# A change to a kernel

A Trainium2 kernel in Tile. Each change is traced through the code before it is run; then its result is given, and at the end why.

## The inputs

From the reference program:

~~~python
D_MODEL = 1024
BATCH = 1
SEQ = 256
DEPTH = 1
CTX_LEN = 256
GRID_W = 64
EPS = 1e-6
HG_HEADS = 4
HG_DK = 128
HG_DV = 128
HG_KDIM = HG_HEADS * HG_DK
HG_WIDTH = HG_HEADS * HG_DV
CHUNK = 32
HY_WIDTH = 512
HY_SHORT = 3
HY_EMB = 33
HY_FILTER_HIDDEN = 64
HY_FILTER_SCALE = 0.05
HY_DECAY_TARGET = 1e-2
HY_FAST_PCT = 0.3
HY_SLOW_PCT = 1.5
SPLIT_POINTS = (HG_KDIM, 2 * HG_KDIM, 3 * HG_KDIM, 3 * HG_KDIM + HG_WIDTH,
                3 * HG_KDIM + 2 * HG_WIDTH, 3 * HG_KDIM + 2 * HG_WIDTH + 3 * HY_WIDTH)
IN_WIDTH = 3 * HG_KDIM + 2 * HG_WIDTH + 3 * HY_WIDTH + 2 * D_MODEL
N_GROUPS = 4
EXPERTS_PER_GROUP = 8
TOP_K = 2
D_EXPERT = 512
F32 = jnp.float32
DEPTH_2 = 2
N_RET_HEADS = 4
RET_HEAD_DIM = 128
N_GLA_HEADS = 4
GLA_KEY_DIM = 64
GLA_VAL_DIM = 128
GLA_GATE_RANK = 16
GLA_GATE_NORM = 16.0
D_FF = 4 * D_MODEL
CHUNK_2 = 64
ROPE_BASE = 10000.0
LN2 = 0.6931471805599453
RET_W = N_RET_HEADS * RET_HEAD_DIM
GLA_K = N_GLA_HEADS * GLA_KEY_DIM
MIX_W = RET_W + GLA_V
def setup_inputs(seed=0):
    out = dict(first_inputs(seed))
    for name, value in second_inputs(seed + 1).items():
        if name != "x":
            out[name + "_2"] = value
    return out
def setup_inputs(seed=0):
    import zlib
    import numpy as np
    out = dict(_drawn_inputs(seed))
    spreads = {}
    factors = {'ctx': 8.0,
     'c_ctx': 8.0,
     'ada_b': 3.046,
     'norm1_g': 3.208,
     'hgrn_lb': 4.907,
     'hgrn_norm_g': 6.71,
     'hy_conv_b': 8.0,
     'hy_filt_b1': 3.816,
     'hy_filt_freq1': 5.273,
     'hy_filt_freq2': 6.138,
     'moe_router_g_b': 28.287,
     'moe_router_e_b': 24.729,
     'norm1_g_2': 4.085,
     'gla_gate_b_2': 3.722,
     'gla_norm_g_2': 8.0,
     'norm2_g_2': 4.344,
     'final_g_2': 2.712,
     'norm2_g': 2.979}
    for name, (base, spread) in spreads.items():
        noise = np.random.default_rng([zlib.crc32(name.encode()), seed]).standard_normal(out[name].shape)
        drawn = base * np.exp(spread * noise) if base else spread * noise
        out[name] = jnp.asarray(drawn.astype(out[name].dtype))
    for name, factor in factors.items():
        out[name] = (out[name] * factor).astype(out[name].dtype)
    return out
~~~

## The kernel

This version passes the check below. Parts that the changes do not touch are left out, as marked.

~~~python
import math
from contextlib import ExitStack
import numpy as np
import concourse.bass as bass
import concourse.tile as tile
from concourse import mybir
F32 = mybir.dt.float32
F32R = mybir.dt.float32r
I32 = mybir.dt.int32
AF = mybir.ActivationFunctionType
OP = mybir.AluOpType
AX = mybir.AxisListType
PSUM = bass.MemoryType.PSUM
P = 128
D = 1024
T = 256
# ... lines 17 to 19 left out
def _consts():
    if CONSTS:
        return CONSTS
# ... lines 23 to 29 stand in the diff
    omega = (1.0 / (f32(10000.0) ** (np.arange(256, dtype=f32) / f32(256)))).astype(f32)
    def emb(pos):
        a = (pos[:, None] * omega[None, :]).astype(f32).astype(f64)
        return np.concatenate([np.sin(a), np.cos(a)], -1)
    CONSTS["k_pos"] = np.concatenate(
        [chan(emb(np.arange(T // 64, dtype=f32))), chan(emb(np.arange(64, dtype=f32)))], 1).astype(f32)
    same = (p[:, None] // 32) == (p[None, :] // 32)
    mf = same & (p[:, None] <= p[None, :])
    mb = same & (p[:, None] >= p[None, :])
    t = np.arange(T)
    rf = np.tile((t % 32 != 0)[None], (P, 1))
    rb = np.tile((t % 32 != 31)[None], (P, 1))
    CONSTS["k_hg"] = np.concatenate([mf, mb, rf, rb, (p[:, None] // 32) == np.arange(4)[None]], 1).astype(f32)
    n = np.arange(T, dtype=f64)
    th = 2.0 * math.pi * (np.outer(n, n) % 512) / 512.0
# ... lines 45 to 48 left out
    G = np.concatenate([w[:, None] * np.cos(th), -2.0 * np.sin(th)], 0) / 512.0
# ... lines 50 to 52 left out
    CONSTS["k_dft"] = np.concatenate([Fp, Gp], 1).astype(f32)
    tl = np.linspace(0.0, 1.0, T, dtype=f32)[:, None]
    ang = (f32(2.0 * math.pi) * np.arange(T, dtype=f32) / f32(T))[:, None] * \
        np.linspace(1e-4, 15, 16, dtype=f32)[None, :]
    a = ang.astype(f32).astype(f64)
    CONSTS["k_z"] = np.ascontiguousarray(np.concatenate([tl, np.cos(a), -np.sin(a)], -1).astype(f32).T)
    deltas = np.abs(np.linspace(math.log(1e-2) / 1.5, math.log(1e-2) / 0.3, 512, dtype=f32))
    win = np.exp((-tl * deltas).astype(f32).astype(f64))
# ... lines 61 to 67 stand in the diff
    tt = np.arange(512)
    rs = np.where((p < 64)[:, None], (tt % 64 != 0)[None], (tt % 64 != 63)[None])
# ... lines 70 to 72 left out
    inv = (f32(10000.0) ** (-np.arange(32, dtype=f32) / f32(32))).astype(f32)
    pos = np.stack([r, col])
    ang = (pos[p // 64][:, :] * inv[p % 32][:, None]).astype(f32).astype(f64)
    cos = np.cos(ang)
    sin = np.sin(ang) * np.where(p % 64 < 32, -1.0, 1.0)[:, None]
    s = np.arange(T).reshape(2, P).T
# ... lines 79 to 90 left out
class Pool:
    def __init__(self, pool, bufs, same=()):
        self.pool, self.bufs, self.same = pool, bufs, dict(same)
    def tile(self, shape, dtype, tag=None, name=None):
        tag = self.same.get(tag or name, tag or name)
        return self.pool.tile(list(shape), dtype, tag=tag, name=name, bufs=self.bufs.get(tag, 1))
class K:
    def __init__(self, nc, tc, I, out, cap=64, dbg=None):
        self.nc, self.tc, self.I, self.out = nc, tc, I, out
        self.cap = cap
        self.nraw, self.nsplit, self.wx = 0, 0, None
        self.bg, self.hold, self.norm, self.sums = [], None, None, {}
        self.dbg = dbg or {}
        self.es = ExitStack()
# ... lines 105 to 110 stand in the diff
        nc_.scalar.dma_start(self.kres, I["k_res"])
        self.ident = self.kres[:, 0:128]
        self.hot = self.kres[:, 128:160]
        self.ones = self.cp.tile([P, 256], F32, name="ones")
        nc_.vector.memset(self.ones, 1.0)
        self.onec = self.ones[:, 0:1]
        self.epsc = self.cp.tile([P, 1], F32, name="epsc")
        nc_.vector.memset(self.epsc, EPS)
        self.xT = self.cp.tile([P, 8, T], F32, name="xT")
        self.par = self.cp.tile([P, 3, P], F32, name="par")
    def dump(self, name, ap):
        if name in self.dbg:
            self.nc.sync.dma_start(self.dbg[name], ap)
    def mm(self, shape=(P, 512), name="mm"):
        return self.ps.tile(list(shape), F32, tag="mm", bufs=3, name=name)
    def tr(self, shape=(P, 512), name="tr"):
        return self.ps.tile(list(shape), F32, tag="tr", bufs=2, name=name)
    def at(self, shape=(P, 512), name="at"):
        return self.ps.tile(list(shape), F32, tag="at", bufs=3, name=name)
    def raw(self, ap, pool=None, tag="raw"):
        k, c = ap.shape[1], ap.shape[2]
        if pool is None:
            self.nraw += 1
            pool = self.wp if self.wx is None or self.nraw % 5 % 2 == 0 else self.wx
        t = pool.tile([P, 2048], F32, tag=tag, name="raw")
        v = t[:, :k * c].rearrange("p (k c) -> p k c", c=c)
        self.nc.sync.dma_start(v, ap)
        return v
    def tick(self):
        while self.bg:
            try:
                if self.hold is None:
                    next(self.bg[0])
                else:
                    with self.tc.issue_after(self.hold):
                        self.hold = None
                        next(self.bg[0])
                return
            except StopIteration:
                self.bg.pop(0)
# ... lines 151 to 159 left out
        hi = pool.tile([P, 2048], F32R, tag="whi", name="whi")
# ... lines 161 to 166 left out
    def split_act(self, hi, lo, src, eng="act"):
        a = self.nc.scalar.copy(hi, src) if eng == "act" else self.nc.vector.tensor_copy(hi, src)
        return a.ins, self.nc.vector.tensor_tensor(lo, src, hi, op=OP.subtract).ins
    def mm3(self, out, ah, al, bh, bl, first, last):
        mt = self.nc.tensor.matmul
        mt(out, ah, bh, start=first, stop=False)
        mt(out, ah, bl, start=False, stop=False)
        mt(out, al, bh, start=False, stop=last)
    def param_pack(self, i, rows, pool, eng):
        nc = self.nc
        n = sum(r for _, r in rows)
# ... lines 178 to 181 left out
        for j, (ap, r) in enumerate(rows):
            (eng, self.nc.sync)[j % 2].dma_start(t[o:o + r], ap)
            o += r
# ... lines 185 to 199 stand in the diff
                if q == 0:
                    yield
            row = pool.tile([2, 512], F32, name="adarow2")
            nc.scalar.copy(row, pt[:2])
            p2 = self.tr((P, 4, 128))
            for j in range(4):
                nc.tensor.transpose(p2[:, j, :2], row[:, j * P:(j + 1) * P], self.ident[:2, :2])
            nc.vector.tensor_copy(m.rearrange("p (i j) -> p j i", i=2)[:, 4 * c:4 * c + 4], p2[:, :, :2])
            yield
        fin(m)
    def ada(self, pool, w, col0, svecs, fin, tag="acc", src=()):
# ... lines 211 to 213 left out
        for c in range(2):
# ... lines 215 to 233 left out
            row = pool.tile([8, P], F32, tag="adarow", name="adarow")
# ... lines 235 to 242 left out
    def rstd(self, out, ss, n):
        nc = self.nc
        self.sqrt = nc.scalar.activation(out, ss, AF.Sqrt, bias=self.epsc[:out.shape[0]], scale=1.0 / n).ins
        nc.vector.reciprocal(out, out)
    def stats(self, pool, src, n):
        nc = self.nc
        ss = self.mm()
# ... lines 250 to 253 left out
        r = pool.tile([P, T], F32, tag="rstd", name="rstd")
        self.rstd(r[:, :n], ss[:, :n], D)
        return r
    def square(self, pool, ps, x, k, scale=1.0):
# ... lines 258 to 270 left out
    def rows(self, pool, cols):
        nc = self.nc
        cd = pool.tile([P, T], F32, tag="sq", name="cd")
        for a in range(2):
            self.cd = nc.vector.tensor_scalar(cd[:, a * P:(a + 1) * P], self.ident, cols[:, a:a + 1], None,
                                              op0=OP.mult).ins
        pt = self.at()
        nc.tensor.matmul(pt[:, :T], self.ones[:, :P], cd, start=True, stop=True)
        return pt[:, :T]
    def rstd_rows(self, pool, ss):
        cs = self.cols = pool.tile([P, 2], F32, tag="cs", name="cs")
        self.rstd(cs, ss, D)
        return self.rows(pool, cs)
    def norm_mod(self, pool, src, A, B, hi=None, lo=None, h32=None, r=None, ks=range(8)):
        nc = self.nc
        if r is None:
            r = self.stats(pool, src, T)
        for k in ks:
            t = pool.tile([P, T], F32, tag="nt", name="nt")
            nc.vector.scalar_tensor_tensor(t, src[:, k], A[:, k:k + 1], r, op0=OP.mult, op1=OP.mult)
            if h32 is not None:
                nc.scalar.activation(h32[:, k], t, AF.Identity, bias=B[:, k:k + 1])
                continue
            self.act = nc.scalar.activation(hi[:, k], t, AF.Identity, bias=B[:, k:k + 1]).ins
            self.hold = nc.vector.scalar_tensor_tensor(lo[:, k], t, B[:, k:k + 1], hi[:, k].bitcast(F32),
                                                       op0=OP.add, op1=OP.subtract).ins
# ... lines 297 to 318 left out
def params_c(s, pool):
    nc, I = s.nc, s.I
    r = lambda ap: ap.rearrange("(r p) -> r p", p=P)
    row = pool.tile([P, P], F32, tag="adarow", name="crow")
    nc.scalar.dma_start(row[0:8], r(I["c"][0]))
    nc.sync.dma_start(row[8:16], r(I["c_ctx"]))
    pt = s.tr()
# ... lines 326 to 329 left out
    nc, I = s.nc, s.I
# ... lines 331 to 341 left out
def params(s, pool):
    nc, I = s.nc, s.I
# ... lines 344 to 351 left out
    s.sc2 = s.cp.tile([P, 16], F32, name="sc2")
# ... lines 353 to 358 left out
def fin_shift(s, m, off, bias, name):
    nc = s.nc
    t = s.cp.tile([P, 8], F32, tag=name, name=name)
    nc.vector.tensor_tensor(t, m[:, off:off + 8], bias, op=OP.add)
    return t
def fin_scale(s, m, off, bias, g, name):
    nc = s.nc
    t = s.cp.tile([P, 8], F32, tag=name, name=name)
    nc.vector.tensor_tensor(t, m[:, off:off + 8], bias, op=OP.add)
    nc.vector.scalar_tensor_tensor(t, t, 1.0, g, op0=OP.add, op1=OP.mult)
# ... lines 369 to 375 stand in the diff
    z = pool.tile([64, T], F32, tag="nt", name="fz")
# ... lines 377 to 381 left out
    w3 = pool.tile([64, 1024], F32, tag="b4", name="fw3")
    nc.scalar.dma_start(w3, I["hy_filt_w3"][0])
    fb = pool.tile([64, 4], F32, name="fb")
    for i, n in enumerate(("hy_filt_b1", "hy_filt_freq1", "hy_filt_b2", "hy_filt_freq2")):
        nc.scalar.dma_start(fb[:, i:i + 1], I[n].rearrange("o f -> f o"))
    win = pool.tile([P, 2, 512], F32, tag="b4", name="win")
# ... lines 388 to 403 left out
    h1 = pool.tile([64, T], F32, tag="nt", name="fh1")
# ... lines 405 to 407 left out
    h2 = pool.tile([64, T], F32, tag="nt", name="fh2")
# ... lines 409 to 411 left out
    hp = pool.tile([P, 2, 512], F32, tag="b4", name="hp")
# ... lines 413 to 424 left out
    for f in range(4):
# ... lines 426 to 429 left out
        nc.scalar.copy(kf[:, f], pk)
    pk = s.tr()
    for a in range(2):
        nc.tensor.matmul(pk[:1], s.F[:, a, 256:257], hp[:, a], start=a == 0, stop=a == 1)
    nc.scalar.copy(kf[:1, 2], pk[:1])
    s.kf = kf
    s.dump("kf", kf)
def block1_mixer(s):
    nc, tc, I = s.nc, s.tc, s.I
    mt = nc.tensor.matmul
    with tc.tile_pool(name="p1", bufs=1) as pool_:
        pool = Pool(pool_, {"b8": 5, "b4": 3, "s4": 4, "t2": 6, "sq": 3,
# ... lines 442 to 449 stand in the diff
        params_c(s, pool)
# ... lines 451 to 458 left out
        def fin1(m):
            md["A"] = fin_scale(s, m, 0, s.adab[:, 8:16], s.n1g, "mA")
            md["Ac"] = fin_scale(s, m, 8, s.adab[:, 8:16], s.n1g, "mAc")
        both = [s.ada(pool, ada, 0, [sx, s.sc[:, 8:16]], fin0, "s4", (s.wp, "wlo")), s.ada_pe(pool, ada, 1024, s.sc, fin1)]
# ... lines 463 to 476 left out
        s.to_T(tx, s.xT, pos=pos)
# ... lines 478 to 481 left out
        for a0 in (2, 0):
            for c, (wh, wl) in enumerate(wv):
                pv = [s.mm(), s.at()]
                for k in range(8):
                    for a in range(2):
                        sl = slice((a0 + a) * P, (a0 + a + 1) * P)
# ... lines 488 to 533 left out
        pieces = s.ada_pe(pool, I["ada_w_2"][0], 0, s.sc2, fin0)
        def proj(c0, n, act=None):
# ... lines 536 to 552 left out
        osb = pool.tile([P, 2, 4, P], F32, tag="b4", name="osb")
# ... lines 554 to 557 left out
        def t2(name):
            return pool.tile([P, 2, T], F32, tag="t2", name=name)
        def t2v(name):
            return pool.tile([P, 4, P], F32, tag="t2", name=name)
        def hg_pair(hp):
# ... lines 563 to 573 left out
            for j in range(2):
# ... lines 575 to 607 left out
                b4 = b.rearrange("p d (c u) -> p d c u", u=32)
# ... lines 609 to 645 left out
                qm, km = t2("qm"), t2("km")
# ... lines 647 to 686 left out
        uv = pool.tile([P, 4, T], F32, tag="b4", name="uv")
# ... lines 688 to 691 left out
        uvt = pool.tile([P, 2, 512], F32, tag="b4", name="uvt")
# ... lines 693 to 698 left out
        for f in range(2):
            pr, pi = s.at(name="pr"), s.at(name="pi")
# ... lines 701 to 717 left out
        yb = pool.tile([P, 4, T], F32, tag="b4", name="yb")
# ... lines 719 to 727 left out
        for _ in pieces:
            pass
        s.wr = s.cp.tile([P, 8, 36], F32, name="wr")
# ... lines 731 to 734 left out
        s.rb = s.cp.tile([P, 36], F32, name="rb")
# ... lines 736 to 738 left out
        for ch in range(2):
            ux = conv(1024, ch)
            sl = slice(2 * ch, 2 * ch + 2)
# ... lines 742 to 746 left out
        ya = pool.tile([P, 2, 4, P], F32, tag="b4", name="ya")
        for c in range(2):
            wh, wl = s.split(w_in[:, :, 2048 + 256 * c:2304 + 256 * c])
            pg = s.mm((P, 2, 256))
# ... lines 751 to 764 left out
        s.dump("ya", ya)
        yaT = b8([P, 2, 4, T], F32R, name="yaT")
        for a in range(2):
            pt = s.tr((P, 4, P))
            for h in range(4):
                nc.tensor.transpose(pt[:, h], ya[:, a, h], s.ident)
            s.split_act(yaT[:, 0, :, a * P:(a + 1) * P], yaT[:, 1, :, a * P:(a + 1) * P], pt)
# ... lines 772 to 774 left out
        for half in range(2):
            ga = [None, None]
            gb = [None, None]
            for i in range(2):
# ... lines 779 to 785 stand in the diff
                    pt = s.mm((P, 2, T))
                    for j in range(2):
# ... lines 788 to 791 left out
                    nc.vector.tensor_tensor(gt[i], gt[i], pt, op=OP.mult)
            for i in range(2):
# ... lines 794 to 799 stand in the diff
        nc.vector.tensor_tensor(wb, s.wr, s.B2.unsqueeze(2).broadcast_to([P, 8, 36]), op=OP.mult)
        ws = pool.tile([P, 36], F32, tag="sqo", name="ws")
        nc.vector.tensor_reduce(ws, wb.rearrange("p k e -> p e k"), axis=AX.X, op=OP.add)
        pt = s.tr()
# ... lines 804 to 811 stand in the diff
            for j in range(2):
                for k in range(8):
                    s.mm3(pt[:, j], wh[:, k, j * P:(j + 1) * P], wl[:, k, j * P:(j + 1) * P], mh[:, k], ml[:, k],
                          k == 0, k == 7)
            for j in range(2):
                n = 2 * c + j
# ... lines 818 to 826 stand in the diff
    mt = nc.tensor.matmul
    CAP = s.cap
    with tc.tile_pool(name="pm", bufs=1) as pool_:
        pool = Pool(pool_, {"xg": 2, "raw": 2, "selT": 2, "selP": 2,
                            "glo": 2, "hT": 2, "ws": 2, "sq": 4}, {"nt": "sq", "adarow2": "glo"})
# ... lines 832 to 858 stand in the diff
            return ap.broadcast_to([P, 2, n])
        def iob(n):
            return io8[:, :n].unsqueeze(1).broadcast_to([P, 2, n])
        def first_max(x, n, name):
# ... lines 863 to 872 stand in the diff
        eg = small("eg", 4)
        nc.vector.tensor_tensor(eg, gl, bc(gm, 4), op=OP.subtract)
        egx = nc.scalar.activation(eg, eg, AF.Exp).ins
# ... lines 876 to 879 left out
        el = L[:, :, 4:36].rearrange("p a (g e) -> p a g e", e=8)
        ogb = og.unsqueeze(3).broadcast_to([P, 2, 4, 8])
# ... lines 882 to 886 left out
        nc.vector.scalar_tensor_tensor(e8b, o1, -BIG, e8, op0=OP.mult, op1=OP.add)
# ... lines 888 to 894 stand in the diff
        nc.vector.tensor_tensor(w1, w1, ptg, op=OP.mult)
        nc.vector.tensor_tensor(w2, w1, dd, op=OP.mult)
        ce, so = small("ce", 8), small("so", 8)
        nc.vector.tensor_tensor(so, o1, o2, op=OP.add)
        nc.vector.tensor_tensor(ce, o1, bc(w1, 8), op=OP.mult)
        nc.vector.tensor_tensor(o2, o2, bc(w2, 8), op=OP.mult)
# ... lines 901 to 903 left out
        nc.vector.tensor_tensor(comb, ogb, ce.unsqueeze(2).broadcast_to([P, 2, 4, 8]), op=OP.mult)
        nc.vector.tensor_tensor(sele, ogb, so.unsqueeze(2).broadcast_to([P, 2, 4, 8]), op=OP.mult)
# ... lines 906 to 918 stand in the diff
        mx = pool.tile([P, 1], F32, name="mx")
        nc.vector.tensor_reduce(mx, pc[:, :32], axis=AX.X, op=OP.max)
# ... lines 921 to 931 stand in the diff
        wgv = I["moe_w_gate"][0].rearrange("g e (k p) f -> (g e) p k f", p=P)
        wuv = I["moe_w_up"][0].rearrange("g e (k p) f -> (g e) p k f", p=P)
        wdv = I["moe_w_down"][0].rearrange("g e (k p) d -> (g e) p k d", p=P)
# ... lines 935 to 940 stand in the diff
                ob = pool.tile([P, 2, P], F32, tag="hT", name="ob")
                cr = pool.tile([P, T], F32, name="cr", tag="nt")
                pt = s.tr()
                for a in range(2):
                    nc.vector.tensor_scalar(ob[:, a], s.ones[:, :P], ov[:, a], None, op0=OP.mult)
                    mt(pt[:, a * P:(a + 1) * P], ob[:, a], s.ident, start=True, stop=True)
                nc.vector.tensor_copy(cr, pt[:, :T])
                hid = pool.tile([P, 4, T], F32, tag="yl", name="hid")
                for i, w in enumerate((wgv, wuv)):
                    v = pool.tile([P, 8, 512], F32, tag="yh", name="wfall")
                    nc.sync.dma_start(v, w[bass.ds(e, 1)].rearrange("o p k f -> p (o k) f"))
                    for f in range(0, 4, 2):
                        pg = s.mm((P, 2, T))
                        for j in range(2):
                            for k in range(8):
                                mt(pg[:, j], v[:, k, (f + j) * P:(f + j + 1) * P], h32[:, k],
                                   start=k == 0, stop=k == 7)
                        if i == 0:
                            nc.scalar.activation(hid[:, f:f + 2], pg, AF.Silu)
                        else:
                            nc.vector.tensor_tensor(hid[:, f:f + 2], hid[:, f:f + 2], pg, op=OP.mult)
                nc.vector.tensor_tensor(hid, hid, cr.unsqueeze(1).broadcast_to([P, 4, T]), op=OP.mult)
                v = pool.tile([P, 4, D], F32, tag="yh", name="wfall")
                nc.sync.dma_start(v, wdv[bass.ds(e, 1)].rearrange("o p k d -> p (o k) d"))
                for c in range(2):
                    for n in range(0, 4, 2):
                        pd = s.mm((P, 2, T))
                        for j in range(2):
                            for k in range(4):
                                mt(pd[:, j], v[:, k, 512 * c + (n + j) * P:512 * c + (n + j + 1) * P], hid[:, k], start=k == 0, stop=k == 3)
                        for j in range(2):
                            m = 4 * c + n + j
                            nc.vector.scalar_tensor_tensor(s.xT[:, m], pd[:, j], s.gt2[:, m:m + 1], s.xT[:, m],
                                                           op0=OP.mult, op1=OP.add)
# ... lines 975 to 977 left out
        yh = pool.tile([P, 4, D], F32R, name="yh")
        yl = pool.tile([P, 2, D], F32R, name="yl")
        quads = {}
        todo = []
        def step():
            if todo:
                todo.pop(0)()
        def dispatch(qd):
            sel = pool.tile([P, 2, 4, 128], F32R, tag="sel", name="sel")
            for a in range(2):
                for i in range(4):
                    s.hold = nc.vector.tensor_scalar(sel[:, a, i], io64, rank[:, a, 4 * qd + i:4 * qd + i + 1], None,
                                                     op0=OP.is_equal).ins
# ... lines 991 to 997 stand in the diff
            quads[qd] = (xg, selT, selP, ws)
            def gather(k):
                px = s.at((P, 2, 4, 64))
                for i, tk in enumerate((th, tl)):
                    for a in range(2):
                        mt(px[:, i], tk[:, a, k * P:(k + 1) * P], sel[:, a, :, :64], start=a == 0, stop=a == 1)
                nc.scalar.copy(xg[:, k].rearrange("p e h j -> p h e j"), px)
            def back(i):
                e = 4 * qd + i
                pt = s.tr((P, 2, 256))
# ... lines 1008 to 1011 left out
                h0 = 64 * (i % 2)
# ... lines 1013 to 1019 left out
            if qd == 0:
# ... lines 1021 to 1024 left out
        def gate_up(e):
            xg, _, _, ws = quads[e // 4]
            i = e % 4
            halves = []
            for m, w in enumerate((wgv, wuv)):
                pg = s.mm()
                for c in range(2):
                    if m == 1 and c == 1 and e % 4 > 0:
                        v = s.raw(w[e][:, 4:8])
                        for k in range(4, 8):
                            x = xg[:, k, i].rearrange("p h j -> p (h j)")
                            mt(pg, x.bitcast(F32), v[:, k - 4], start=False, stop=k == 7)
                        continue
                    if pre:
                        with tc.issue_after(s.hold):
                            wh, wl = s.split(None, pre.pop(0))
                    else:
                        wh, wl = s.split(w[e][:, 4 * c:4 * c + 4])
                    for kk in range(4):
                        k = 4 * c + kk
                        x = xg[:, k, i].rearrange("p h j -> p (h j)")
                        mt(pg, x, wh[:, kk], start=k == 0, stop=False)
                        mt(pg, x, wl[:, kk], start=False, stop=k == 7)
                    step()
                g = pool.tile([64, 512], F32, tag="glo", name="glo")
                nc.scalar.copy(g, pg[64:])
                nc.vector.tensor_tensor(g, g, pg[:64], op=OP.add)
                halves.append(g)
            g, u = halves
            silu = nc.scalar.activation(g, g, AF.Silu).ins
            if e == 31:
                with tc.issue_after(silu):
# ... lines 1057 to 1064 left out
        def down(e, hT):
            i = e % 4
            h0 = 64 * (i % 2)
            for c in range(2):
                wh, wl = s.split(wdv[e][:, :, 512 * c:512 * c + 512])
                pd = s.mm()
# ... lines 1071 to 1074 left out
                sl = slice(512 * c, 512 * c + 512)
                nc.scalar.copy(yh[:, i, sl], pd)
                nc.vector.tensor_tensor(yl[h0:h0 + 64, i // 2, sl], pd[:64], yh[:64, i, sl], op=OP.subtract)
        def combine(qd):
            _, selT, selP, _ = quads.pop(qd)
            def part(c):
                po = s.at((P, 2, T))
                for j in range(2):
                    sl = slice((c + j) * P, (c + j + 1) * P)
# ... lines 1084 to 1099 left out
            def last(c):
                part(c)
                if c in ahead:
                    with tc.issue_after(s.act), tc.issue_after(s.hold):
                        s.vg2.append(s.split(w2[:, :, 2560 + 256 * len(s.vg2):2816 + 256 * len(s.vg2)]))
            return [lambda c=c: (last if qd == 7 else part)(c) for c in range(0, 8, 2)]
        w2 = I["w_in_2"][0].rearrange("(k p) c -> p k c", p=P)
        s.vg2, ahead = [], (4,)
        ss = []
        def context():
            s.ctx2 = s.raw(I["ctx_2"][0].rearrange("(a p) d -> p a d", p=P))
            cs = pool.tile([P, 2], F32, name="cs")
            for a in range(2):
                nc.scalar.activation(pool.tile([P, D], F32, tag="sel", name="csq"), s.ctx2[:, a], AF.Square,
                                     accum_out=cs[:, a:a + 1])
# ... lines 1115 to 1120 stand in the diff
            if e < 32:
                if e % 4 == 2 and e < 28:
                    todo += dispatch(e // 4 + 1)
                hTs[e] = gate_up(e)
            if e > 0:
                down(e - 1, hTs.pop(e - 1))
# ... lines 1127 to 1129 left out
                if e % 4 == 0:
                    todo += combine(e // 4 - 1)
                    step()
        while todo:
            step()
        c12 = s.cp.tile([P, 2], F32, name="c12")
# ... lines 1136 to 1139 left out
        nc.scalar.activation(c12, c12, AF.Sqrt, scale=1.0 / D)
# ... lines 1141 to 1144 left out
        s.hold = None
        s.dump("x2", s.xT)
def block2(s):
    nc, tc, I = s.nc, s.tc, s.I
    mt = nc.tensor.matmul
    with tc.tile_pool(name="pb", bufs=1) as pool_:
        pool = Pool(pool_, {"b8": 5, "t2": 12, "nt": 3, "sx": 2, "rm": 1, "etot": 2, "st": 4},
                    {"sq": "t2", "acc": "b8"})
# ... lines 1153 to 1161 left out
        def t2(name, shape=None):
            return pool.tile(shape or [P, 512], F32, tag="t2", name=name)
        def b8(shape, dt=F32, name="b8"):
# ... lines 1165 to 1176 stand in the diff
        with tc.issue_after(normed):
            r1 = s.rows(pool, s.c1)
            for k in range(8):
                nc.vector.scalar_tensor_tensor(s.xT[:, k], s.xT[:, k], s.fng[:, k:k + 1], r1, op0=OP.mult, op1=OP.mult)
        s.dump("xb1", s.xT)
        def gla_params(l):
            gng = pool.tile([P, P], F32, name="gng")
            nc.scalar.dma_start(gng, I["gla_norm_g_2"][l:l + 1].broadcast_to([P, P]))
# ... lines 1185 to 1195 left out
        for l in range(2):
            need = l == 0
            NT = 4 if need else 2
            TW = 512 if need else T
# ... lines 1200 to 1206 left out
            def fin(i):
                c0 = bias[:, 8 * i:8 * i + 8]
# ... lines 1209 to 1226 left out
            def proj_t(c0, tiles, sink):
                wh, wl = s.split(w_in[:, :, c0:c0 + 256])
                s.tick()
                for a0 in range(0, tiles, 2):
                    pt = s.mm((P, 2, 256))
                    for a in range(2):
                        sl = slice((a0 + a) * P, (a0 + a + 1) * P)
# ... lines 1234 to 1236 left out
            def values(c0, name, order=(0, 2)):
# ... lines 1238 to 1242 left out
                for a0 in order:
# ... lines 1244 to 1246 left out
                    for c, (wh, wl) in enumerate(ws):
                        pt = [s.mm(), s.mm()]
                        for k in range(8):
                            for a in range(2):
                                sl = slice((a0 + a) * P, (a0 + a + 1) * P)
# ... lines 1252 to 1258 left out
            pd, = proj(3584, width=32)
# ... lines 1260 to 1263 left out
            for hp in range(2):
# ... lines 1265 to 1270 left out
                for j in range(2):
                    for d in range(2):
                        nc.scalar.activation(qst2[j][64 * d:64 * d + 64, :TW], pt[64 * j:64 * j + 64, :TW], AF.Copy,
                                             scale=0.125)
                for j in range(2):
                    h = 2 * hp + j
                    kst, qst = kst2[j], qst2[j]
                    pg = s.tr()
# ... lines 1279 to 1363 left out
                    for d, m in ((0, maskF), (1, maskB)):
                        ps_ = slice(64 * d, 64 * d + 64)
                        pa = s.at((P, 4, P))
                        for a in range(NT):
                            sl = slice(a * P, (a + 1) * P)
# ... lines 1369 to 1384 left out
            for hp in range(2):
# ... lines 1386 to 1393 left out
                for j in range(2):
# ... lines 1395 to 1409 left out
                    qd = t2("qd", [P, 2, T])
# ... lines 1411 to 1478 left out
            yh, yl = hh, hl
# ... lines 1480 to 1639 left out
def emit(nc, tc, I, out, cap=64, dbg=None):
# ... lines 1641 to 1649 left out
    arrays, I = {}, {}
# ... lines 1651 to 1661 left out
~~~

## The check

Each version is built for the chip and then run in the instruction-level simulator with its race detector on. The run must end, and the outputs must be finite and agree with the reference within bounds. A version can fail by a data race, a semaphore race, a deadlock, NaN or inf, wrong values, a read of memory that it has not written, or a refusal by the build. The simulator fills memory that was never written with NaN and refuses most reads of bytes that still belong to an earlier tile. Tile gives a tile its slot at its first write; tiles of one tag take their slots in the order in which the code first writes them, while other ready work may be reordered; a deadlock over slots is found when the kernel is built.

## Change 1, to the kernel above

~~~diff
--- before.py
+++ after.py
@@ -23,7 +23,7 @@
     f32, f64 = np.float32, np.float64
     p = np.arange(P)
     CONSTS["k_res"] = np.concatenate(
-        [np.eye(P), np.tile((np.arange(32) == 15)[None], (P, 1))], 1).astype(f32)
+        [np.eye(P), np.tile((np.arange(24) == 15)[None], (P, 1)), np.tile(np.arange(8)[None], (P, 1))], 1).astype(f32)
     r = np.repeat(np.arange(T // 64, dtype=f32), 64)
     col = np.tile(np.arange(64, dtype=f32), T // 64)
     chan = lambda e: e.T.reshape(4, P, -1).transpose(1, 0, 2).reshape(P, -1)
@@ -61,7 +61,7 @@
     CONSTS["k_win"] = np.ascontiguousarray(win.reshape(2, P, 512).transpose(1, 0, 2).reshape(P, 1024).astype(f32))
     tri = p[:, None] <= p[None, :]
     CONSTS["k_moe"] = np.concatenate(
-        [tri, np.tile(np.arange(128)[None] % 64, (P, 1)), np.tile(np.arange(8)[None], (P, 1))], 1).astype(f32)
+        [tri, np.tile(np.arange(128)[None] % 64, (P, 1))], 1).astype(f32)
     same = (p[:, None] // 64) == (p[None, :] // 64)
     mf = same & (p[:, None] <= p[None, :])
     mb = same & (p[:, None] > p[None, :])
@@ -105,6 +105,7 @@
         e = self.es.enter_context
         self.cp = Pool(e(tc.tile_pool(name="cp", bufs=1)), {})
         self.wp = Pool(e(tc.tile_pool(name="wp", bufs=1)), {"raw": 3, "whi": 2, "wlo": 2})
+        self.xp = Pool(e(tc.tile_pool(name="xp", bufs=1)), {})
         self.ps = e(tc.tile_pool(name="ps", bufs=2, space=PSUM))
         nc_ = nc
         self.kres = self.cp.tile([P, 160], F32, name="kres")
@@ -185,15 +186,18 @@
         pt = self.tr()
         nc.tensor.transpose(pt[:, :P], t, self.ident)
         nc.vector.tensor_copy(self.par[:, i], pt[:, :P])
-    def ada_pe(self, pool, w, col0, s16, fin):
+    def ada_pe(self, pool, w, col0, s16, fin, got=()):
         nc = self.nc
         sv = s16.rearrange("p (i k) -> p k i", i=2)
         m = pool.tile([P, 16], F32, tag="adam", name="adam")
         for c in range(2):
             pt = self.mm()
             for q in range(2):
-                v = self.raw(w[512 * q:512 * q + 512, col0 + 512 * c:col0 + 512 * c + 512]
-                             .rearrange("(k p) c -> p k c", p=P))
+                if got:
+                    v = got[c][:, 4 * q:4 * q + 4]
+                else:
+                    v = self.raw(w[512 * q:512 * q + 512, col0 + 512 * c:col0 + 512 * c + 512]
+                                 .rearrange("(k p) c -> p k c", p=P))
                 for kk in range(4):
                     k = 4 * q + kk
                     nc.tensor.matmul(pt[:2], sv[:, k], v[:, kk], start=k == 0, stop=k == 7)
@@ -369,7 +373,7 @@
     return t
 def hyena_filter(s, pool):
     nc, I = s.nc, s.I
-    dft = pool.tile([P, 2048], F32, tag="dft", name="dft")
+    dft = s.xp.tile([P, 2048], F32, tag="tA", name="dft")
     nc.scalar.dma_start(dft, I["k_dft"])
     s.F = dft[:, :1024].rearrange("p (a f) -> p a f", a=2)
     s.G = dft[:, 1024:].rearrange("p (a t) -> p a t", a=4)
@@ -442,8 +446,8 @@
                             "etot": 2, "adam": 2},
                     {"rstd": "s4", "nt": "sq", "prow": "sqo", "adarow": "sqo"})
         w_in = I["w_in"][0].rearrange("(k p) c -> p k c", p=P)
-        hh = pool.tile([P, 8, 512], F32R, tag="hh", name="hh")
-        hl = pool.tile([P, 8, 512], F32R, tag="hl", name="hl")
+        hh = s.xp.tile([P, 8, 512], F32R, tag="h0", name="hh")
+        hl = s.xp.tile([P, 8, 512], F32R, tag="h1", name="hl")
         def b8(shape, dt=F32, name="b8"):
             return pool.tile(shape, dt, tag="b8", name=name)
         ctxT = b8([P, 8, T], name="ctxT")
@@ -779,7 +783,7 @@
                 for lst, c0 in ((ga, 4096), (gb, 5120)):
                     pt = proj(c0 + 512 * half + 256 * i, T)
                     lst[i] = pool.tile([P, 2, T], F32, tag="s4", name="gate")
-                    nc.scalar.activation(lst[i], pt, AF.Sigmoid)
+                    gated = nc.scalar.activation(lst[i], pt, AF.Sigmoid).ins
             for w, y, gt, first in ((wpa, yaT, ga, True), (wpb, ybT, gb, False)):
                 wh, wl = s.split(w[:, :, 512 * half:512 * half + 512])
                 for i in range(2):
@@ -794,6 +798,8 @@
                 nc.vector.tensor_tensor(ga[i], ga[i], gb[i], op=OP.add)
                 sl = slice(4 * half + 2 * i, 4 * half + 2 * i + 2)
                 s.split_act(mh[:, sl], ml[:, sl], ga[i])
+        with tc.issue_after(gated):
+            nc.scalar.preload_act_table_set("sqrt_and_friends")
         s.drain()
         wo = I["w_out"][0].rearrange("(k p) c -> p k c", p=P)
         wb = pool.tile([P, 8, 36], F32, tag="q2", name="wb")
@@ -804,8 +810,34 @@
         mt(pt[:, :36], s.ones[:, :P], ws, start=True, stop=True)
         nc.vector.tensor_tensor(s.rb, s.rb, pt[:, :36], op=OP.add)
         nc.vector.tensor_tensor(s.wr, s.wr, s.A2.unsqueeze(2).broadcast_to([P, 8, 36]), op=OP.mult)
-        s.ss = s.at()[:, :2]
-        s.gate = [s.at() for _ in range(2)]
+        db = pool.tile([P, 8, P], F32, tag="b4", name="db")
+        nc.vector.tensor_tensor(db, s.ident.unsqueeze(1).broadcast_to([P, 8, P]),
+                                s.B2.unsqueeze(2).broadcast_to([P, 8, P]), op=OP.mult)
+        banks = [s.at() for _ in range(3)]
+        s.b2row = []
+        for i, n in enumerate((3, 3, 2)):
+            v = banks[i][:, 128:128 + 128 * n]
+            mt(v, s.ones[:, :P], db[:, 3 * i:3 * i + n].rearrange("p k t -> p (k t)"), start=True, stop=True)
+            s.b2row.append((384 * i, 128 * n, v))
+        s.gate = [b[:, :36] for b in banks[:2]]
+        s.ss = banks[2][:, :2]
+        s.adaw = []
+        for c in range(2):
+            v = s.xp.tile([P, 8, 512], F32, tag=f"h{c}", name="adaw")
+            nc.sync.dma_start(v, I["ada_w_2"][0][:, 1024 + 512 * c:1536 + 512 * c].rearrange("(k p) c -> p k c", p=P))
+            s.adaw.append(v)
+        s.xa = s.xp.tile([P, 2, D], F32, tag="tA", name="xa")
+        def routed(c):
+            xs = pool.tile([P, 2, T], F32, tag="t2", name="xs")
+            p4 = s.tr((P, 2, 2, P))
+            for j in range(2):
+                n = 2 * c + j
+                for a in range(2):
+                    mt(s.gate[a], s.xT[:, n, a * P:(a + 1) * P], s.wr[:, n], start=n == 0, stop=n == 7)
+                s.act = nc.scalar.activation(xs[:, j], s.xT[:, n], AF.Copy, scale=s.A2[:, n:n + 1]).ins
+                for a in range(2):
+                    s.turned = nc.tensor.transpose(p4[:, a, j], xs[:, j, a * P:(a + 1) * P], s.ident).ins
+            nc.scalar.copy(s.xa[:, :, 256 * c:256 * c + 256], p4.rearrange("p a j t -> p a (j t)"))
         for c in range(4):
             wh, wl = s.split(wo[:, :, 256 * c:256 * c + 256])
             pt = s.mm((P, 2, T))
@@ -818,9 +850,13 @@
                 nc.vector.scalar_tensor_tensor(s.xT[:, n], pt[:, j], s.gt1[:, n:n + 1], s.xT[:, n],
                                                op0=OP.mult, op1=OP.add)
                 s.square(pool, s.ss, s.xT, n)
-        for k in range(8):
-            for a in range(2):
-                mt(s.gate[a][:, :36], s.xT[:, k, a * P:(a + 1) * P], s.wr[:, k], start=k == 0, stop=k == 7)
+            if c:
+                routed(c - 1)
+        s.cols = s.cp.tile([P, 2], F32, tag="c12", name="cols")
+        s.rstd(s.cols, s.ss, D)
+        routed(3)
+        with tc.issue_after(s.sqrt), tc.issue_after(s.act):
+            nc.scalar.preload_act_table_set("exp_and_others")
     s.dump("x1", s.xT)
 def moe(s):
     nc, tc, I = s.nc, s.tc, s.I
@@ -832,27 +868,16 @@
         bias = s.adab2[0]
         def fin1(m):
             s.md2 += [fin_scale(s, m, 8 * i, bias[:, 8:16], s.n1g2[0], f"mA{i}") for i in range(2)]
-        pieces = s.ada_pe(pool, I["ada_w_2"][0], 1024, s.sc2, fin1)
-        h32 = pool.tile([P, 8, T], F32, tag="xg", name="h32")
-        r = s.rstd_rows(pool, s.ss)
-        km = pool.tile([P, 264], F32, name="km")
+        pieces = s.ada_pe(pool, I["ada_w_2"][0], 1024, s.sc2, fin1, s.adaw)
+        cols = s.cols
+        km = pool.tile([P, 256], F32, name="km")
         nc.scalar.dma_start(km, I["k_moe"])
-        tri, io64, io8 = km[:, 0:128], km[:, 128:256], km[:, 256:264]
+        tri, io64, io8 = km[:, 0:128], km[:, 128:256], s.kres[:, 152:160]
         L = pool.tile([P, 2, 36], F32, name="L")
         for a in range(2):
-            nc.vector.scalar_tensor_tensor(L[:, a], s.gate[a][:, :36], s.cols[:, a:a + 1], s.rb, op0=OP.mult, op1=OP.add)
-        next(pieces)
-        s.norm_mod(pool, s.xT, s.A2, s.B2, h32=h32, r=r)
-        s.dump("h2", h32)
-        th = pool.tile([P, 2, D], F32R, name="th")
-        tl = pool.tile([P, 2, D], F32R, name="tl")
-        for a in range(2):
-            for half in range(2):
-                pt = s.tr((P, 4, P))
-                for k in range(4):
-                    nc.tensor.transpose(pt[:, k], h32[:, 4 * half + k, a * P:(a + 1) * P], s.ident)
-                sl = slice(512 * half, 512 * half + 512)
-                thc, tlc = s.split_act(th[:, a, sl], tl[:, a, sl], pt.rearrange("p k t -> p (k t)"))
+            nc.vector.scalar_tensor_tensor(L[:, a], s.gate[a], cols[:, a:a + 1], s.rb, op0=OP.mult, op1=OP.add)
+        with tc.issue_after(s.turned):
+            next(pieces)
         def small(name, n):
             return pool.tile([P, 2, n], F32, name=name)
         def bc(ap, n):
@@ -863,10 +888,9 @@
             m, o, i = small(name + "m", 1), small(name + "o", n), small(name + "i", 1)
             nc.vector.tensor_reduce(m, x, axis=AX.X, op=OP.max)
             nc.vector.tensor_tensor(o, x, bc(m, n), op=OP.is_equal)
-            nc.vector.tensor_scalar(o, o, -64.0, 64.0, op0=OP.mult, op1=OP.add)
-            nc.vector.tensor_tensor(o, o, iob(n), op=OP.add)
+            nc.vector.scalar_tensor_tensor(o, o, -64.0, iob(n), op0=OP.mult, op1=OP.add)
             nc.vector.tensor_reduce(i, o, axis=AX.X, op=OP.min)
-            nc.vector.tensor_tensor(o, iob(n), bc(i, n), op=OP.is_equal)
+            nc.vector.tensor_tensor(o, o, bc(i, n), op=OP.is_equal)
             return m, o
         gl = L[:, :, 0:4]
         gm, og = first_max(gl, 4, "g")
@@ -888,7 +912,8 @@
         m2, o2 = first_max(e8b, 8, "b")
         dd = small("dd", 1)
         nc.vector.tensor_tensor(dd, m2, m1, op=OP.subtract)
-        nc.scalar.activation(dd, dd, AF.Exp)
+        with tc.issue_after(nc.scalar.activation(dd, dd, AF.Exp).ins):
+            nc.scalar.preload_act_table_set("silu_and_others")
         w1, w2 = small("w1", 1), small("w2", 1)
         nc.vector.tensor_scalar(w1, dd, 1.0, None, op0=OP.add)
         nc.vector.reciprocal(w1, w1)
@@ -906,13 +931,6 @@
         cv = comb.rearrange("p a g e -> p a (g e)")
         sv = sele.rearrange("p a g e -> p a (g e)")
         s.dump("comb", cv)
-        pr = s.at((P, 2, 256))
-        mt(pr[:, 0, :32], tri, sv[:, 0], start=True, stop=True)
-        mt(pr[:, 1, :32], s.ones[:, :P], sv[:, 0], start=True, stop=False)
-        mt(pr[:, 1, :32], tri, sv[:, 1], start=False, stop=True)
-        rank = pool.tile([P, 2, 32], F32, name="rank")
-        nc.vector.tensor_tensor(rank, pr[:, :, :32], sv, op=OP.mult)
-        nc.vector.tensor_scalar(rank, rank, -1.0, None, op0=OP.add)
         pc = s.at()
         for a in range(2):
             mt(pc[:, :32], s.ones[:, :P], sv[:, a], start=a == 0, stop=a == 1)
@@ -921,11 +939,25 @@
         mxi = pool.tile([P, 1], I32, name="mxi")
         nc.vector.tensor_copy(mxi, mx)
         most = nc.values_load(mxi[0:1, 0:1], min_val=0, max_val=T)
+        pr = s.at((P, 2, 256))
+        mt(pr[:, 0, :32], tri, sv[:, 0], start=True, stop=True)
+        mt(pr[:, 1, :32], s.ones[:, :P], sv[:, 0], start=True, stop=False)
+        mt(pr[:, 1, :32], tri, sv[:, 1], start=False, stop=True)
+        rank = pool.tile([P, 2, 32], F32, name="rank")
+        nc.vector.tensor_tensor(rank, pr[:, :, :32], sv, op=OP.mult)
+        nc.vector.tensor_scalar(rank, rank, -1.0, None, op0=OP.add)
         over = pool.tile([P, 2, 32], F32, name="over")
         nc.vector.tensor_scalar(over, rank, float(CAP), None, op0=OP.is_ge)
         routed = nc.vector.tensor_tensor(over, over, cv, op=OP.mult).ins
-        for _ in pieces:
-            pass
+        th = pool.tile([P, 2, D], F32R, name="th")
+        tl = s.xa.bitcast(F32R)
+        for c0, n, row in s.b2row:
+            for a in range(2):
+                sl = slice(c0, c0 + n)
+                nc.vector.scalar_tensor_tensor(s.xa[:, a, sl], s.xa[:, a, sl], cols[:, a:a + 1], row,
+                                               op0=OP.mult, op1=OP.add)
+                s.split_act(th[:, a, sl], tl[:, a, sl], s.xa[:, a, sl])
+        next(pieces)
         s.wx = pool
         identr = pool.tile([P, P], F32R, name="identr")
         nc.vector.tensor_copy(identr, s.ident)
@@ -935,6 +967,8 @@
         ahead = [(e, m, c) for e in range(1) for m in range(2) for c in range(2)]
         pre = [s.raw((wgv, wuv)[m][e][:, 4 * c:4 * c + 4]) for e, m, c in ahead[:5]]
         with tc.If(most > CAP):
+            h32 = s.xp.tile([P, 8, T], F32, tag="h1", name="h32")
+            s.norm_mod(pool, s.xT, s.A2, s.B2, h32=h32, r=s.rows(pool, cols))
             with tc.For_i(0, 32) as e:
                 ov = pool.tile([P, 2, 1], F32, name="ov")
                 nc.vector.tensor_copy(ov, over[:, :, bass.ds(e, 1)])
@@ -991,7 +1025,7 @@
             if CAP < 64:
                 sv_ = sel.rearrange("p a e (h j) -> p a e h j", h=2)[:, :, :, :, CAP:]
                 nc.vector.tensor_scalar(sv_, sv_, 0.0, None, op0=OP.mult)
-            xg = pool.tile([P, 8, 4, 2, 64], F32R, tag="xg", name="xg")
+            xg = s.xp.tile([P, 8, 4, 2, 64], F32R, tag=f"h{qd % 2}", name="xg")
             selT = pool.tile([P, 4, T], F32R, tag="selT", name="selT")
             selP = pool.tile([P, 2, T], F32R, tag="selP", name="selP")
             ws = pool.tile([64, 4], F32, tag="ws", name="ws")
@@ -1115,6 +1149,7 @@
             s.rstd(cs, cs, D)
             s.rc2 = s.cp.tile([P, T], F32, tag="r1", name="rc2")
             nc.vector.tensor_copy(s.rc2, s.rows(pool, cs))
+        todo += [lambda: next(pieces), lambda: list(pieces)]
         todo += dispatch(0)
         hTs = {}
         for e in range(33):
@@ -1165,12 +1200,12 @@
             return pool.tile(shape, dt, tag="b8", name=name)
         fa = pool.tile([P, 8], F32, name="fa")
         nc.vector.tensor_tensor(fa, s.fng, s.md2[2], op=OP.mult)
-        hh = pool.tile([P, 8, 512], F32R, tag="hh", name="hh")
-        hl = pool.tile([P, 8, 512], F32R, tag="hl", name="hl")
+        hh = s.xp.tile([P, 8, 512], F32R, tag="h0", name="hh")
+        hl = s.xp.tile([P, 8, 512], F32R, tag="h1", name="hl")
         s.norm_mod(pool, s.xT, fa, s.md2[0], hh[:, :, :T], hl[:, :, :T], r=s.r12)
         with tc.issue_after(s.act), tc.issue_after(s.hold):
             s.vg2.append(s.split(I["w_in_2"][0].rearrange("(k p) c -> p k c", p=P)[:, :, 2816:3072]))
-        c2T = pool.tile([P, 8, T], F32, name="c2T")
+        c2T = s.xp.tile([P, 8, T], F32, tag="tA", name="c2T")
         s.to_T(s.ctx2, c2T)
         s.norm_mod(pool, c2T, s.md2[3], s.md2[1], hh[:, :, T:], hl[:, :, T:], r=s.rc2)
         normed = s.hold
~~~

### Trace

1. Hunks in the diff's order.
 - `k_res`: columns 128:152 hold the one-hot, 152:160 hold arange(8). `k_moe`: 264 to 256 columns.
 - New pool `xp`, one slot per tag.
 - `ada_pe`: new argument `got`, weights taken from resident tiles.
 - dft moves to `tA`; hh and hl of block 1 move to `h0` and `h1`.
 - `gated` and table preloads.
 - `db`, three `at` banks shared by B2 rows, gate and ss; `adaw` on h0/h1; `xa` on tA; `routed(c)`.
 - moe: h32 and its transposes removed from the main path; `first_max` shortened; `pc` before `pr`; th/tl built from xa; pieces advanced by `next`.
 - In the `If`: `h32` on `h1`.
 - `xg` on `h{qd % 2}`; the rest of pieces in `todo`; block2 hh, hl, c2T on `xp`.

2. Constants. `self.hot = self.kres[:, 128:160]` now has 0..7 in its last eight columns. Its readers are in left-out lines. `row = pool.tile([8, P]...)` in `ada` suggests an 8-wide window starting at 15-j, j 0..7, ending at column 23 at most, but that is not printed. `io8 = s.kres[:, 152:160]` is 8 columns and matches 24+8=32. `km` is [P,256] against 128+128 columns, so the DMA shapes agree.

3. `first_max`. Does the shorter form keep the first maximum? With o in {0,1}, o becomes index-64 at a maximum and index elsewhere. The minimum is firstindex-64, and all values are distinct, so `is_equal` against it leaves one 1. Exact small integers; closed.

4. Space. `xp` is h0 16 KiB, h1 16 KiB, tA 8 KiB = 40 KiB. Block 1 loses dft 8 + hh 16 + hl 16 = 40. moe loses xg 2*16 + tl 8 = 40. Block 2 loses hh, hl, c2T = 40. `db` is 4 KiB, the size of a b4 tile such as [P,2,512]. No growth of note.

5. PSUM banks. Rows take columns 128:512 (n=3) or 128:384 (n=2), gate takes 0:36, ss takes 0:2. Each fits 512 fp32. Does a later start matmul destroy a row? The Trainium skill's PSUM page says `first_mm` clears the bits of the bank, not the data. The rows are single finished matmuls, so they survive the gate's start at n=0. The opposite order, a row start after gate or ss had begun, would cut an open sum. The row matmuls need only `db`; gate and ss need the updated xT, which comes after the wo projections and later in the PE trace. No printed line pushes the rows behind them.

6. `at` has three slots, all held by `banks`. `pc = s.at()` needs one of the three banks free, yet their last readers are in the `s.b2row` loop written below. Is that a cycle? Those readers use xa, cols and the row, write xa and th, and take no `at` tile and nothing from pc. They are ready work and may run ahead of pc, after which the slot opens. `values_load` stands between them in the text, but carries no data edge to them. This leans on reordering within straight-line code, yet no cycle is printed.

7. `routed(c)`. For c=0..3, n runs 0..7, with start at 0 and stop at 7. `routed(c-1)` comes after both STTs of c-1. xs is [P,2,T], p4 is 512 fp32, one bank, and each quarter of xa is 256 wide, so 4*256 = D. The rows cover 0:384, 384:768, 768:1024. xa*rstd+B2 equals the old h2 transposed. Closed.

8. Slot order of `h0`. First writes: hh, adaw[0], xg(0), xg(2), and so on. adaw[0] is read by `ada_pe` at c=0.

9. Slot order of `h1`. First writes in code order: hl, adaw[1] (its DMA in block 1), `h32` inside `tc.If(most > CAP)`, xg(1), and so on. h32's first write, in `norm_mod`, needs adaw[1] released. Where are adaw[1]'s last readers?

10. Run the generator by hand. In `ada_pe` each c yields after q==0 and again after the `m` copy: four yields, then `fin(m)`.
 - `next(pieces)` under `issue_after(s.turned)`: c=0, q=0, reads got[0][:, 0:4].
 - `next(pieces)` after the b2row loop: c=0, q=1, reads got[0][:, 4:8]; adaw[0] is finished.
 - `todo` first lambda: c=1, q=0, reads got[1][:, 0:4].
 - `todo` second lambda, `list(pieces)`: c=1, q=1, reads got[1][:, 4:8], then fin1.
 Both readers of adaw[1] are traced from `step()` in `gate_up`, below the whole `If`.
 Could a left-out `next(pieces)` change this? One extra leaves q=1 of c=1 for the first lambda, still below the `If`. Two extra would finish the last yield before the `If`, and the plain `next` in `todo` would raise StopIteration. So adaw[1] has a reader below the `If` in every version that can be traced.

11. Can that reader be hoisted above the `If` to break the wait? The block is scheduled as one unit, with nothing outside interleaved. It also writes `mm` tiles (`pg`, `pd`), and `pt = self.mm()` for c=1 is first traced afterwards. Tiles of one tag are first written in code order, so the c=1 `pt` must follow the mm tiles of the `If`. Within the unit, the `pg` matmuls read `h32[:, k]`. The chain is: h32 waits for adaw[1]'s release; the release waits for the matmuls into c=1's pt; pt waits behind pg in the `If`; pg waits for h32. That closes a cycle. It does not depend on whether `most > CAP` holds at run time, as slots are assigned when the kernel is built.

12. Remaining places. `cols` and the later `c12` share one cp tag; cols' last reads (the `If` and the row loop) precede c12, so there is no conflict. `tA` goes dft, xa, c2T. xa is read as `tl` by the gathers, all traced before block 2. xg(0) on h0 comes after adaw[0] is done. The contrast is telling: h0 is free at the `If`, h1 is not.

13. Weighing. The `pc`/banks dependence of step 6 resolves by reordering. The unseen readers of `hot` are a small risk of wrong values, but come after the build. The `h1` cycle of steps 9 to 11 is met first, at slot assignment, on every schedule. The forecast is a deadlock found when the kernel is built.

Verdict before the run: it deadlocks (chance of passing: 9 in 100).

### Result

The version deadlocked.

~~~text
DeadlockException: Deadlock detected!
Tile h32_3596 (needed by I-3595, BassTileConditionalBlock from kernel.py::969) is waiting for a slot of tag 'h1' of pool 'xp' (bufs=1); all of that tag's slots are held by adaw_3139.
Tile whi_3910 (needed by I-3912, InstTensorCopy from kernel.py::165) is waiting for a slot of tag 'whi' (without tag= or offset=, a tile's tag is its name) of pool 'pm' (bufs=1); all of that tag's slots are held by whi_3839.
Tile whi_3946 (needed by I-3948, InstTensorCopy from kernel.py::165) is waiting for a slot of tag 'whi' (without tag= or offset=, a tile's tag is its name) of pool 'wp' (bufs=2); all of that tag's slots are held by whi_3856, whi_3890.
Tile sel_4059 (needed by I-4060, InstTensorScalarPtr from kernel.py::1023) is waiting for a slot of tag 'sel' (without tag= or offset=, a tile's tag is its name) of pool 'pm' (bufs=1); all of that tag's slots are held by sel_3777.
Tile raw_4025 (needed by I-4026, InstDMACopy from kernel.py::138) is waiting for a slot of tag 'raw' (without tag= or offset=, a tile's tag is its name) of pool 'wp' (bufs=3); all of that tag's slots are held by raw_3593, raw_3966, raw_4006.
Tile raw_4042 (needed by I-4043, InstDMACopy from kernel.py::138) is waiting for a slot of tag 'raw' (without tag= or offset=, a tile's tag is its name) of pool 'pm' (bufs=2); all of that tag's slots are held by raw_3944, raw_3992.
If the tiles on a line above must be live at the same time, raise bufs= for their tag or give some of them another tag.
  line 1693, in kernel: with tile.TileContext(nc) as tc:
~~~

## Trying a fix

Steps 9 to 11 found this: h32_3596, needed by the conditional block I-3595, waits for `h1`, held by adaw_3139, whose last readers are traced below the block. A repair must give h32 a slot already free there; step 12 names `h0`, which keeps the deferred pieces.

~~~diff
--- before.py
+++ after.py
@@ -968,5 +968,5 @@
         pre = [s.raw((wgv, wuv)[m][e][:, 4 * c:4 * c + 4]) for e, m, c in ahead[:5]]
         with tc.If(most > CAP):
-            h32 = s.xp.tile([P, 8, T], F32, tag="h1", name="h32")
+            h32 = s.xp.tile([P, 8, T], F32, tag="h0", name="h32")
             s.norm_mod(pool, s.xT, s.A2, s.B2, h32=h32, r=s.rows(pool, cols))
             with tc.For_i(0, 32) as e:
~~~

`adaw[0]` has its last reader in the second `next(pieces)`, above the `If`, and `xg` of quad 0 is first written below it, so `h0` passes in order. h32 needs 8 KiB of its 16 KiB, with no growth. The other waiting tiles should follow once the block runs. What remains is hidden behind the build: unprinted readers of `hot`, and two extra `todo` entries that delay quad 0's `back` work. Chance of passing: 77 in 100.

The patched version was refused by the build.

~~~text
DOES NOT COMPILE: [INTERNAL_ERROR] [NCC_INLA001] Unhandled exception with message: === BIR verification failed ===
Reason: Instruction output is consumed by FP32r matmult I-3793 but is not rounded to FP32r
Instruction: I-3279
Opcode: TensorCopy
Instruction Source: (TensorCopy: I-3279)Source Kernel "kernel:"File "kernel.py",line 840
Output index: 0
Argument AP:
Access Pattern: [[2048,128],[1024,2],[1,256]]
Offset: 0
Memory Location: {xa_3141}@SB<0,121280>(128x8192)#Internal DebugInfo: <xa_3141||[128, 2, 1024]>
[cut]
~~~

### A second try, on top of the first

The slot deadlock is gone, and a refusal that it hid now shows: the compiler rejects TensorCopy I-3279, whose output xa_3141 is consumed by FP32r matmult I-3793 without being rounded. I-3279 is the `nc.scalar.copy(s.xa[...], p4...)` in `routed`; its 256-wide runs at step 1024 match. Change 1 set `tl = s.xa.bitcast(F32R)`, so the gathers' `tk` operand is the same tile that holds plain F32 data, although the subtraction overwrites it first. Rounding xa itself would lose the low half. A repair can give tl a separate F32R tile without growth: the modulated rows go into an F32 tile in the `yh` slot, idle until the `If`; then xa ends and tl takes `tA`. No other printed line bitcasts F32 data to F32R.

~~~diff
--- before.py
+++ after.py
@@ -951,11 +951,15 @@
         routed = nc.vector.tensor_tensor(over, over, cv, op=OP.mult).ins
         th = pool.tile([P, 2, D], F32R, name="th")
-        tl = s.xa.bitcast(F32R)
+        tok = pool.tile([P, 2, D], F32, tag="yh", name="tok")
         for c0, n, row in s.b2row:
             for a in range(2):
                 sl = slice(c0, c0 + n)
-                nc.vector.scalar_tensor_tensor(s.xa[:, a, sl], s.xa[:, a, sl], cols[:, a:a + 1], row,
+                nc.vector.scalar_tensor_tensor(tok[:, a, sl], s.xa[:, a, sl], cols[:, a:a + 1], row,
                                                op0=OP.mult, op1=OP.add)
-                s.split_act(th[:, a, sl], tl[:, a, sl], s.xa[:, a, sl])
+        tl = s.xp.tile([P, 2, D], F32R, tag="tA", name="tl")
+        for c0, n, row in s.b2row:
+            for a in range(2):
+                sl = slice(c0, c0 + n)
+                s.split_act(th[:, a, sl], tl[:, a, sl], tok[:, a, sl])
         next(pieces)
         s.wx = pool
~~~

Every write to th and tl is now an F32R output, and tok and xa feed no FP32r matmul. tok takes 8 KiB of the 16 KiB `yh` slot and is released before `wfall` and yh; tl takes the 8 KiB that xa leaves, since all its reads are traced before tl's first write. The verifier might judge by address rather than tile, yet `yh` already mixes both types. Wrong values from `hot` or the shifted `todo` order remain possible. Chance of passing: 80 in 100.

The patched version passed the check.

The run confirms both edits together; the patched version was not run on a chip. It cures the slot cycle and the refusal, and keeps the deferred pieces in `todo`. It gives up the in-place split: `tl` first takes `tA` after the last read of `s.xa`, so every subtraction that writes `tl` comes after all the row products. The first try said that a repair must give `h32` a slot already free at the `If`. That is too strong: running `pieces` out above the `If` would also release `h1`, at the price of the deferral. The fear about the shifted `todo` order was a guess at what `dispatch` returns. No other place needs mending.

## Why change 1 failed

The deciding rules are the single slot of each `xp` tag, first writes in code order, as stated under "The check", and the `If` scheduled as one unit. Before the change, `h32` used the `xg` tag of moe's own pool, `ada_pe` read its weights through `raw`, and `for _ in pieces` ran the generator out above the `If`, so no later reader held the slot that `h32` needed.

The second fault has its own rule, shown by the refusal: an instruction such as this TensorCopy that writes a tile read by an FP32r matmul must write it rounded to FP32r. A later rounded write over the same bytes did not satisfy the build. Before the change `tl` was an F32R tile of its own, written only by the subtraction in `split_act`.

On a chip. The build stops while the instructions are being ordered, so no program exists and nothing reaches a chip.

The trace in hindsight. The forecast was right, by the right cause. Steps 9 and 10 decided it, and they hold. The four yields, the 40 KiB sums and the 4 KiB of `db` recount correctly. Step 11's chain through `mm` tiles is likely; the message confirms the holder and the waiter only.

Step 2 rested on left-out readers of `hot`, and its window was a guess. The patched version keeps that constant and passed, so the doubt came to nothing under the check. Step 6's reading of `pc` and the three banks agrees with the message, which names no `at` wait, and the patched version passed with `pc = s.at()` where it was.

The trace had a second fault within reach. Step 12 notes that xa is read as `tl` by the gathers, but does not ask whether all writes to that tile are rounded. The deadlock hid this until the first try.

To carry over. When tiles move to a shared one-slot tag and their reads sit in a generator, count the yields consumed before each later tile of that tag is first written, above all when that write stands inside a conditional block. When a tile is reused through a bitcast to F32R, check every write to it, not the last one alone.
